# A change to a kernel

A Trainium2 kernel in raw Bass. Each change is traced through the code before it is run; then its result is given, and at the end why.

## The inputs

From the reference program:

~~~python
D_MODEL = 1024
BATCH = 1
SEQ = 256
DEPTH = 2
N_MIXERS = 2
N_RET = (DEPTH + 1) // 2
N_LRU = DEPTH // 2
RET_HEADS = D_MODEL // 256
RET_DK = 256
RET_DV = 2 * RET_DK
RET_QK_W = RET_HEADS * RET_DK
RET_V_W = RET_HEADS * RET_DV
RET_CHUNK = 128
ROPE_BASE = 10000.0
LRU_WIDTH = 1536
LRU_BLOCK = 256
LRU_BLOCKS = LRU_WIDTH // LRU_BLOCK
LRU_CONV = 4
LRU_C = 8.0
D_FF = ((8 * D_MODEL // 3 + 255) // 256) * 256
NORM_EPS = 1e-6
DEPTH_2 = 1
GRID_W = 64
CTX_LEN = 256
D_SSD = D_MODEL
SSD_HEADDIM = 64
SSD_HEADS = D_SSD // SSD_HEADDIM
SSD_GROUPS = 4
SSD_HEADS_PER_GROUP = SSD_HEADS // SSD_GROUPS
SSD_STATE = 128
CONV_W = 5
CHUNK = 128
CONV_DIM = D_SSD + 2 * SSD_GROUPS * SSD_STATE
D_FOURIER = D_MODEL // 2
FOURIER_GROUPS = 4
FOURIER_CH = D_FOURIER // FOURIER_GROUPS
D_MIX = D_SSD + D_FOURIER
D_PROJ = D_SSD + CONV_DIM + 2 * SSD_HEADS + D_FOURIER
N_EXPERT_GROUPS = 4
EXPERTS_PER_GROUP = 8
N_EXPERTS = N_EXPERT_GROUPS * EXPERTS_PER_GROUP
TOP_K_INNER = 2
def setup_inputs(seed=0):
    out = dict(first_inputs(seed))
    for name, value in second_inputs(seed + 1).items():
        if name != "x":
            out[name + "_2"] = value
    return out
def setup_inputs(seed=0):
    import zlib
    import numpy as np
    out = dict(_drawn_inputs(seed))
    spreads = {}
    factors = {'lru_gate_b': 14.461,
     'ctx_2': 4.232,
     'norm1_2': 2.885,
     'conv_b_2': 8.0,
     'd_skip_2': 200.0,
     'ssd_norm_2': 3.546,
     'b_rg_2': 21.957,
     'b_re_2': 18.345,
     'norm2_2': 3.251}
    for name, (base, spread) in spreads.items():
        noise = np.random.default_rng([zlib.crc32(name.encode()), seed]).standard_normal(out[name].shape)
        drawn = base * np.exp(spread * noise) if base else spread * noise
        out[name] = jnp.asarray(drawn.astype(out[name].dtype))
    for name, factor in factors.items():
        out[name] = (out[name] * factor).astype(out[name].dtype)
    return out
~~~

## The kernel

This version passes the check below. Parts that the changes do not touch are left out, as marked.

~~~python
from contextlib import ExitStack
import numpy as np
import concourse.bass as bass
from concourse import mybir
F32 = mybir.dt.float32
F32R = mybir.dt.float32r
I32 = mybir.dt.int32
ALU = mybir.AluOpType
ACT = mybir.ActivationFunctionType
AX_X = mybir.AxisListType.X
P = 128
T = 256
D = 1024
KD = D // P
# ... lines 15 to 18 left out
KL = LW // P
LCONV = 4
LPAD = LCONV - 1
FF = 2816
KF = FF // P
# ... lines 24 to 37 left out
BPC = 8
# ... lines 39 to 42 left out
STAT, MODB = 6, 7
# ... lines 44 to 91 left out
TILE, _seq = {}, []
# ... lines 93 to 109 left out
_tiles("ffn_in0", 2 * KF // 2)
# ... lines 111 to 117 left out
_tiles("lru_out", 4)
_mod(4)
_tiles("ffn_in1", 2 * KF // 2)
# ... lines 121 to 164 left out
    TILE[_item] = _n
# ... lines 166 to 168 left out
SCATTER_BANKS = GATHER0[0], STAT, MODB, _last
# ... lines 170 to 173 left out
def two_blocks(nc, a, out):
    ctx = ExitStack()
    with ctx:
# ... lines 177 to 184 left out
        ps = ctx.enter_context(nc.psum_tensor("ps", [P, 8, 512], F32))
# ... lines 186 to 188 left out
        ones = sb("ones", [P, P])
# ... lines 190 to 201 left out
        a_all = sb("a_lat", [P, T])
        wdt = sb("wdt", [P, KD, ND])
        HM = sb("HM", [P, 2 * KD, T])
        SQ = sb("SQ", [P, KD, T])
        work = sb("work", [P, 13888])
        spare = sb("spare", [P, 6 * FE])
        a_lat = a_all[0:ND, :]
# ... lines 209 to 212 left out
        lnb, rstd = lr2[:, 0, :], lr2[:, 1, :]
# ... lines 214 to 221 left out
        def col(name, i=0, n=1, rows=P):
            return vec[0:rows, VOFF[name][0] + i:VOFF[name][0] + i + n]
# ... lines 224 to 233 left out
        in_hi, in_lo = over("HM", KD * T, "in_hi", KD, T), over("SQ", 0, "in_lo", KD, T)
        hid_hi, hid_lo = over("work", 0, "hid_hi", KF, T), over("work", KF * T, "hid_lo", KF, T)
# ... lines 236 to 251 left out
        upad, uc, gy, li = at(0, KL, LPAD + T), at(3108, KL, T), at(6180, KL, T), at(9256, KL, T)
        la = at(0, KL, T)
        lr_tail = at(12328, KL - KD, T)
        sp4, nsp4 = small[:, 96:96 + KL], small[:, 108:108 + KL]
        lsp = at(120, 3, KL, of=small)
        half_bias = small[:, 504:504 + 2 * KL]
        go_hi, go_lo = over("work", 0, "go_hi", KL, T), over("work", 9256, "go_lo", KL, T)
# ... lines 259 to 264 stand in the diff
        b_ctx = at(4608, KB, T)
        def xs_both(m):
            lo, hi = m % 4 * T, 1536 + m * T
            return at(lo, 2, hi - lo)[:, :, 0:T]
        xs_tok, b_tok = at(5632, 4, D), at(9728, 2, KB * P)
# ... lines 270 to 279 left out
        xw = cut(ring[SLOT[DENSE - 1]][:, :], 4, D)
# ... lines 281 to 297 left out
        t_raw = at(2048, 2, D, of=flat_hm)
# ... lines 299 to 305 left out
        last_sq = [(csil_flat, wdt_flat), (a_all[:, :], at(9480, T)), (at(7432, T), at(7688, T)), (at(7944, T), at(8200, T))]
# ... lines 307 to 320 left out
        s = {n: sem(n) for n in (
            "ld_vec", "ld_gain", "half_hi", "half_lo", "rtok_full", "rtok_ready", "g_ready", "gate_hi", "gate_lo",  "ld_glob", "ld_ret", "ld_ssd", "ld_ctx", "ld_wdt", "ld_wfour", "ld_route", "four_hi_ready", "y_hi_ready", "y_lo_ready", "dev_ready", "rtk_ready",
# ... lines 323 to 325 left out
            "th_ready", "lsq_arg", "lsq_ready", "g_done", "go_hi_ready", "go_ready", "mod_full", "wt_ready", "ctx_sum", "ctx_full", "ctx_rstd", "ctx_v", "ctx_w", "ctx_hi_ready", "ctx_lo_ready", "coef_ready", "wdt_hi_ready", "wdt_lo_ready", "center_ready", "x_mod",
# ... lines 327 to 332 left out
        def await_room(pe, t):
            if t >= ROT:
                pe.wait_ge(bank_read[t % ROT], t // ROT)
        def await_full(eng, t):
            eng.wait_ge(bank_full[t % ROT], t // ROT + 1)
        def await_read(eng, t):
            eng.wait_ge(bank_read[t % ROT], t // ROT + 1)
        def chunks_by(name, j):
# ... lines 341 to 343 left out
            if name == "ret_out" or name.startswith("ffn_out"):
                return min(first + -(-2 * (j + 1) * (KV if name == "ret_out" else KF) // BPC) + 2, CHUNK_AT["mix_out"][0])
# ... lines 346 to 356 left out
        OUTPUTS = ("ret_out", "ffn_out0", "lru_out", "ffn_out1")
        NORMS = [("ret", 0), ("x", 0), ("ffn", 0), ("x", 1), ("lru", 0), ("x", 2), ("ffn", 1), ("x", 3), ("v", 0), ("h", 0),
                 ("h", 1)]
        def await_norm(eng, n):
            kind, i = NORMS[n]
            if kind == "ffn":
                await_read(eng, TILE[f"ffn_in{i}", KF - 1])
# ... lines 364 to 482 left out
        def _(pool):
            steps = [0]
            def settle(x):
                x.then_inc(s["pool_step"], 1)
                steps[0] += 1
                pool.wait_ge(s["pool_step"], steps[0])
            def sum_squares(i):
                for j in range(1, 4):
                    pool.wait_ge(s["sq_ready"], 4 * i + j + 1)
                    settle(pool.tensor_tensor(out=sq2[:, 0:2, :], in0=sq2[:, 0:2, :], in1=sq2[:, 2 * j:2 * j + 2, :],
                                              op=ALU.add))
                pool.tensor_tensor(out=sq2[:, 0, :], in0=sq2[:, 0, :], in1=sq2[:, 1, :], op=ALU.add).then_inc(
                    s["sum_ready"], 1)
            rstd2 = rstd[:, :].unsqueeze(1).to_broadcast([P, 2, T])
# ... lines 497 to 500 left out
            pool.dma_start(iota[:, :], a["glob"][:, 0:CAP]).then_inc(s["ld_glob"], 16)
            pool.dma_start(ident[:, :], a["glob"][:, CAP:CAP + P]).then_inc(s["ld_glob"], 16)
            pool.dma_start(upper[:, :], a["glob"][:, CAP + P:CAP + 2 * P]).then_inc(s["ld_glob"], 16)
# ... lines 504 to 531 stand in the diff
            sum_squares(4)
            pool.wait_ge(s["mod_full"], len(MOD_GROUPS))
            pool.dma_start(wr[0], a["wroute"][:, 0:4, :]).then_inc(s["ld_route"], 16)
            pool.dma_start(wfour, a["wfour"].rearrange("p (a b) n -> p a (b n)", a=2)).then_inc(s["ld_wfour"], 16)
# ... lines 536 to 539 left out
            for h in range(SH):
# ... lines 541 to 543 left out
                cg = c_lat[:, h // 4:h // 4 + 1, :].to_broadcast([P, 2, T])
                pool.tensor_tensor(out=cut(ce_at[h % 4], 2, T), in0=cut(act2[:, h % 2, :], 2, T), in1=cg, op=ALU.mult).then_inc(
                    s["ce_ready"], 1)
            for j in (1, 2):
                pool.wait_ge(s["sq_ready"], 4 * 6 + j + 1)
                settle(pool.tensor_tensor(out=SQ[:, 0:2, :], in0=SQ[:, 0:2, :], in1=SQ[:, 2 * j:2 * j + 2, :], op=ALU.add))
            pool.tensor_tensor(out=SQ[:, 0, :], in0=SQ[:, 0, :], in1=SQ[:, 1, :], op=ALU.add).then_inc(s["sum_ready"], 1)
        @block.tensor
        def _(pe):
# ... lines 553 to 559 left out
            def mm(o, l, r, start, stop, inc=None):
                i = pe.matmul(o, l, r, start=start, stop=stop)
                if left:
                    assert inc is None
                    i.then_inc(left.pop(), 1)
                elif inc is not None:
                    i.then_inc(inc, 1)
                return i
            def gemm(name, tile, mtiles, ktiles, src, ready=None, cols=T, per=2, first_block=0, first_tile=0):
                for m in range(mtiles):
                    t = TILE[tile, first_tile + m // per]
                    if m % per == 0:
                        await_room(pe, t)
# ... lines 573 to 592 left out
            def split_gemm(name, mtiles, ktiles, hi, lo, ready=None, tile=None, first_m=0, unit=weights):
                for m in range(first_m, mtiles):
                    t = TILE[tile or name, m // 2]
                    if m % 2 == 0:
                        await_room(pe, t)
                    for c in range(ktiles):
                        b = m * ktiles + c
                        if b % BPU == 0:
                            unit(name, b // BPU)
                        n = CHUNK_AT[name][0] + b // BPC
                        if b % BPC == 0:
                            chunk_begin(n)
                        if m == 0 and ready is not None:
                            ready(c)
                        wh, wl = (w[:, b % BPC * P:(b % BPC + 1) * P] for w in (part_hi(n), part_lo(n)))
                        o = bank(t)[:, (m % 2) * T:(m % 2 + 1) * T]
                        mm(o, wh, hi[:, c, :], c == 0, False)
                        mm(o, wh, lo[:, c, :], False, False)
                        mm(o, wl, hi[:, c, :], False, c == ktiles - 1,
                           bank_full[t % ROT] if c == ktiles - 1 and m % 2 == 1 else None)
            def outer_gemm(name, i, after):
                for c in range(KD):
                    n = CHUNK_AT[name][0] + c
                    if c * BPC % BPU == 0 and (i or c):
                        weights(name, c * BPC // BPU)
# ... lines 618 to 622 left out
                    for m in range(BPC):
                        if n == 0 and m == BPC // 2:
                            chunk_begin(0)
                        t = TILE["g" if name == "ret_g" else name, m // 2]
                        if c == 0 and m % 2 == 0:
                            await_room(pe, t)
                        wh, wl = (w[:, m * P:(m + 1) * P] for w in (part_hi(n), part_lo(n)))
                        o = bank(t)[:, (m % 2) * T:(m % 2 + 1) * T]
                        mm(o, wh, in_hi[:, c, :], c == 0 and m % 2 == 0, False)
                        mm(o, wh, in_lo[:, c, :], False, False)
                        mm(o, wl, in_hi[:, c, :], False, c == KD - 1 and m % 2 == 1,
                           bank_full[t % ROT] if c == KD - 1 and m % 2 == 1 else None)
                    after(c)
            def mod_rows(group):
# ... lines 637 to 642 left out
                await_room(pe, t)
# ... lines 644 to 651 left out
            def mod_cols(group):
# ... lines 653 to 655 left out
                fold = cut(col("fold", 0, 4), 2, 2)
# ... lines 657 to 659 left out
            def norm_sums(squares, bk=STAT):
                for j in range(4):
                    squares(j)
                    for c in (2 * j, 2 * j + 1):
                        mm(ps[:, bk, 0:T], ones[:, :], SQ[:, c, :], c == 0, c == KD - 1,
# ... lines 665 to 667 left out
            def output_sums(i):
                pe.wait_ge(s["osum_ready"], i + 1)
                mm(ps[:, STAT, 0:T], ones[:, :], SQ[:, 0, :], True, False)
                pe.wait_ge(s["osq_ready"], 4 * i + 4)
                for c in (KD - 2, KD - 1):
                    mm(ps[:, STAT, 0:T], ones[:, :], SQ[:, c, :], False, c == KD - 1,
                       s["stats_full"] if c == KD - 1 else None)
            def next_input(i, name, groups):
                if i:
                    chunk_end()
                    output_sums(i - 1)
                for u in groups:
                    mod_rows(u)
                def after(c):
# ... lines 682 to 687 stand in the diff
                outer_gemm(name, i, after)
            def turned(t, srcs, last=True):
                for n, src in enumerate(srcs):
# ... lines 691 to 694 left out
            split_gemm("ret_g", KV, KD, in_hi, in_lo, tile="g", first_m=BPC)
            pe.wait_ge(s["rstd_ready"], 1)
            for tau in range(2):
                mm(ps[:, STAT, T + tau:T + tau + 1], rstd[:, tau * P:(tau + 1) * P], ones[:, 0:1], True, True,
                   s["rtok_full"] if tau == 1 else None)
            for h in range(HEADS):
                t = TILE["v", 2 * h]
                await_room(pe, t)
                await_room(pe, t + 1)
                for c in range(KD):
# ... lines 705 to 710 left out
                    for tau in range(2):
                        xh, xl = (x[:, c, tau * P:(tau + 1) * P] for x in (in_hi, in_lo))
# ... lines 713 to 715 left out
            split_gemm("ret_q", KD, KD, in_hi, in_lo, tile="q")
            split_gemm("ret_k", KD, KD, in_hi, in_lo, tile="k")
            def scores(h):
                t = TILE[f"s{h}", 0]
                await_room(pe, t)
# ... lines 721 to 726 left out
            def values(h):
# ... lines 728 to 730 left out
                await_room(pe, t0)
                mm(bank(t0), sT[:, h % 2, 0:P], v[:, 0, h * DV:(h + 1) * DV], True, True, bank_full[t0 % ROT])
                await_room(pe, t1)
                mm(bank(t1), sT[:, h % 2, P:T], v[:, 0, h * DV:(h + 1) * DV], True, False)
                mm(bank(t1), sT[:, h % 2, T:T + P], v[:, 1, h * DV:(h + 1) * DV], False, True, bank_full[t1 % ROT])
            def turn_head(h):
                for tau in range(2):
                    t = TILE[f"t{h}", tau]
                    await_room(pe, t)
# ... lines 740 to 744 left out
            for step, h in ((scores, 0), (scores, 1), (values, 0), (scores, 2), (values, 1), (turn_head, 0), (scores, 3),
                            (values, 2), (turn_head, 1), (values, 3), (mod_rows, 0), (turn_head, 2), (turn_head, 3)):
                step(h)
# ... lines 748 to 758 stand in the diff
            next_input(2, "lru_u", (2,))
            split_gemm("lru_u", KL, KD, in_hi, in_lo, first_m=BPC)
            split_gemm("lru_y", KL, KD, in_hi, in_lo)
            chunk_end()
            for n in range(KL // 2):
# ... lines 764 to 766 left out
                for gate in range(2):
                    t = TILE["lru_gate", 2 * n + gate]
                    await_room(pe, t)
                    for m in range(2):
                        for c in range(2):
                            b = ((n % 3) * 2 + gate) * 4 + m * 2 + c
# ... lines 773 to 780 stand in the diff
                    pe.wait_ge(s["g_done"], 1)
# ... lines 782 to 792 stand in the diff
                        chunk_begin(ch)
                    wh, wl = (x[:, b % BPC * P:(b % BPC + 1) * P] for x in (part_hi(ch), part_lo(ch)))
                    last = n == 2 and c == 3 and m % 2 == 1
                    mm(o, wh, go_hi[:, 4 * n + c, :], False, False)
# ... lines 797 to 800 left out
            next_input(3, "ffn_in1", (4,))
# ... lines 802 to 808 left out
            split_gemm("ctx_b", 2, KD, ctx_hi, ctx_lo, unit=lambda name, i: weights("ssd_b", 0))
            mod_cols(5)
            split_gemm("ctx_b", 3, KD, ctx_hi, ctx_lo, first_m=2)
            pe.wait_ge(s["sum_ready"], 5)
            mm(ps[:, STAT, 0:T], ones[:, :], sq2[:, 0, :], True, True, s["stats_full"])
            split_gemm("ctx_b", KB, KD, ctx_hi, ctx_lo, first_m=3)
# ... lines 815 to 822 left out
            def both(m):
                t, n = TILE["ssd_xs", m], CHUNK_AT["ssd_xs"][0] + m
                await_room(pe, t)
# ... lines 826 to 830 left out
                if m == 0:
# ... lines 832 to 836 left out
                    for c in range(KD):
                        pe.wait_ge(s["in_lo_ready"], KD * 4 + c + 1)
                        wh, wl = (w[:, c * P:(c + 1) * P] for w in (part_hi(n), part_lo(n)))
                        mm(o[:, T:2 * T], wh, in_hi[:, c, :], False, False)
                        mm(o[:, T:2 * T], wh, in_lo[:, c, :], False, False)
                        mm(o[:, T:2 * T], wl, in_hi[:, c, :], False, c == KD - 1,
                           bank_full[t % ROT] if c == KD - 1 else None)
                    return
                for c in range(KD):
# ... lines 846 to 848 left out
                    mm(o[:, T:2 * T], wh, in_hi[:, c, :], False, False)
                    mm(o[:, T:2 * T], wh, in_lo[:, c, :], False, False)
                    mm(o[:, 0:T], wl, ctx_hi[:, c, :], False, False)
                    mm(o[:, T:2 * T], wl, in_hi[:, c, :], False, c == KD - 1, bank_full[t % ROT] if c == KD - 1 else None)
            def turn(m):
                pe.wait_ge(s["wt_ready"], KB // 2 + m + 1)
                t = TILE["turn", m]
                await_room(pe, t)
                x = xs_both(m)
                turned(t, [x[:, n, tau * P:(tau + 1) * P] for n in range(2) for tau in range(2)])
            def turn_b(j):
                pe.wait_ge(s["wt_ready"], j + 1)
                t = TILE["turn_b", j]
                await_room(pe, t)
                turned(t, [b_ctx[:, 2 * j + n, tau * P:(tau + 1) * P] for tau in range(2) for n in range(2)])
            await_room(pe, TILE["ssd_dt", 0])
# ... lines 865 to 867 left out
            for m in range(KX):
                both(m)
                if m == 0:
                    steps_of(1, in_hi, in_lo)
# ... lines 872 to 875 left out
            for j in range(KB // 2):
                split_gemm("ssd_b", 2 * j + 2, KD, in_hi, in_lo, first_m=2 * j, unit=lambda name, i: release("ssd_xs", 1))
                turn(KX - TURN_LAG + j)
            await_unit(pe, UNIT_AT["ssd_c", 0])
            split_gemm("ssd_c", KB, KD, in_hi, in_lo, unit=lambda name, i: release("ssd_b", 0))
            def dft_in(g):
                t = TILE["dft", 3 * g]
                await_room(pe, t)
# ... lines 884 to 888 left out
            def dft_tokens(g):
                t = TILE["dft", 3 * g + 1]
                await_room(pe, t)
# ... lines 892 to 896 left out
            def dft_out(g):
                t = TILE["dft", 3 * g + 2]
                await_room(pe, t)
# ... lines 900 to 902 left out
            def gate_tile(j):
                split_gemm("ssd_z", 2 * j + 2, KD, in_hi, in_lo, first_m=2 * j)
            split_gemm("ssd_f", FG, KD, in_hi, in_lo)
# ... lines 906 to 911 left out
            await_room(pe, t)
# ... lines 913 to 924 left out
            await_room(pe, t)
            for c in range(KD):
                mm(bank(t)[:, 0:NR], mod[:, 3 * KD + c, 0:1].to_broadcast([P, P]), wr[c // 4][:, c % 4, :], c == 0,
# ... lines 928 to 937 left out
            def carried_states():
# ... lines 939 to 942 left out
                for g in range(SG_):
                    t = TILE["state", g]
                    await_room(pe, t)
# ... lines 946 to 964 left out
            def four_first(j):
                await_room(pe, TILE["mix_out", j])
# ... lines 967 to 974 left out
            for kind, i in head_order():
# ... lines 976 to 981 left out
                elif kind == "cb":
                    t = TILE["cb", i]
                    await_room(pe, t)
# ... lines 985 to 987 left out
                elif kind == "row":
                    t = TILE["row", i]
                    await_room(pe, t)
# ... lines 991 to 996 left out
                else:
                    t = TILE["y", i]
                    await_room(pe, t)
# ... lines 1000 to 1029 left out
            for j in (2, 3):
                await_room(pe, TILE["mix_out", j])
            n_outer = KD * (FG + 2)
            for b in range(KD * (KX + FG)):
# ... lines 1034 to 1048 left out
                if c == KX - 1 and m % 2 == 1 and m > 1:
                    if m == 3:
                        await_room(pe, TILE["route", 0])
# ... lines 1052 to 1063 left out
            for half in range(2):
                for tau in range(2):
                    tt = TILE["t_tok", 2 * half + tau]
                    await_room(pe, tt)
                    turned(tt, [X[:, 4 * half + c, tau * P:(tau + 1) * P] for c in range(4)])
            t = TILE["route", 1]
            await_room(pe, t)
# ... lines 1071 to 1123 left out
            with pe.Fori(0, n_rounds) as r:
                def one_pair(p, b=0):
# ... lines 1126 to 1180 left out
                    if last:
                        for _ in range(WARM_END):
                            mm(ps[:, UP_BANK, 0:T], ones[:, :], spare[:, 0:T], True, True)
# ... lines 1184 to 1192 left out
                    def columns(w, c, lo, n):
                        return lambda e, dh: w[:, (2 * e + c % 2) * D + dh * 512 + lo:(2 * e + c % 2) * D + dh * 512 + lo + n]
# ... lines 1195 to 1220 left out
                    for done in range(4):
                        pe.wait_ge(s["last_sq_ready"], r * 4 + (done + 1))
                        for c in range(2):
                            lo = (2 * done + c) % 4 * CAP
                            mm(ps[lo:lo + CAP, Y_BANK, 0:T], ones[:, 0:CAP], last_sq[done][c], done < 2, done > 1,
# ... lines 1226 to 1234 left out
            mm(ps[:, GATE_BANK, 0:T], ones[:, :], gs, True, True, s["stats_full"])
        @block.scalar
        def _(act):
            steps = [0]
            def fn(o, i, f, inc=None, **kw):
                x = act.activation(o, i, f, **kw)
                if inc is not None:
                    x.then_inc(inc, 1)
                return x
            def settle(x):
                x.then_inc(s["act_step"], 1)
                steps[0] += 1
                act.wait_ge(s["act_step"], steps[0])
# ... lines 1248 to 1256 left out
            def load_norm_tables():
                act.preload_act_table_set(NORM_TABLES)
            def inv_rms(n, bk=STAT, loaded=False, copies=1):
                if not loaded:
                    load_norm_tables()
# ... lines 1262 to 1264 left out
                settle(fn(lnb[:, :], ps[:, bk, 0:T], ACT.Ln, scale=1.0 / (copies * D), bias=col("eps")))
                fn(rstd[:, :], lnb[:, :], ACT.Exp, s["rstd_ready"], scale=-0.5)
# ... lines 1267 to 1269 left out
            def next_input(i, name, groups):
# ... lines 1271 to 1274 left out
                for j in range(4):
                    for c in (2 * j, 2 * j + 1):
# ... lines 1277 to 1280 left out
                        fn(in_hi[:, c, :], X[:, c, :], ACT.Identity, s["in_hi_ready"], scale=col("norm_g", 2 * i * KD + c))
# ... lines 1282 to 1286 left out
                for u in groups:
                    mod_read(u)
                weights_hi(first + KD)
# ... lines 1290 to 1295 stand in the diff
                read(TILE["mod", i], act2[:, i % 2, :])
            def mixer_out(name, before=None):
                for j in range(4):
# ... lines 1299 to 1301 left out
                    if j == 3:
                        load_norm_tables()
# ... lines 1304 to 1331 left out
            def input_hi(i):
                for c in range(KD):
                    act.wait_ge(s["h_ready"], KD * i + c + 1)
                    fn(in_hi[:, c, :], H[:, c, :], ACT.Copy, s["in_hi_ready"])
                act.wait_ge(s["in_lo_ready"], KD * (i + 1))
            act.wait_ge(s["ones_set"], 1)
            fn(small[:, 501:502], ones[:, 0:1], ACT.Identity)
# ... lines 1339 to 1341 left out
            fn(csil[:, :, 0:2], cut(col("c", 0, 2 * KD), KD, 2), ACT.Silu, s["csil_ready"])
# ... lines 1343 to 1346 left out
            for j in range(8):
                h, tau = divmod(j, 2)
                weights_hi(chunks_by("ret_v", h))
                if j == 0:
                    act.wait_ge(s["rtok_ready"], 1)
                    act.wait_ge(s["lsp_dve"], 1)
                    fn(lsp[:, 0, :], lsp[:, 0, :], ACT.Exp, s["lsp_act"], scale=-1.0)
                if j == 2:
                    act.wait_ge(s["lsp_dve"], 2)
                    fn(lsp[:, 2, :], lsp[:, 1, :], ACT.Ln, s["lsp_act"])
                read(TILE["v", j], v[:, tau, h * DV:(h + 1) * DV], ACT.Identity, scale=rtok[:, tau:tau + 1])
# ... lines 1358 to 1366 left out
            def deviation(h):
                for j in (2 * h, 2 * h + 1):
                    act.wait_ge(s["omv_ready"], j + 1)
                    fn(osd[:, j:j + 1], omv[:, j, 1:2], ACT.Sqrt, s["osd_ready"], bias=col("eps"))
# ... lines 1371 to 1374 left out
            next_input(1, "ffn_in0", (1,))
            def context_hi(j):
                act.wait_ge(s["ctx_v"], j + 1)
                act.wait_ge(s["coef_ready"], 1)
                for c in (2 * j, 2 * j + 1):
                    fn(cx[:, c, :], cx[:, c, :], ACT.Identity, s["ctx_w"], scale=coef[:, 0, c:c + 1], bias=mod[:, c, 1:2])
                act.wait_ge(s["ctx_w"], 2 * j + 2)
                for c in (2 * j, 2 * j + 1):
                    fn(ctx_hi[:, c, :], cx[:, c, :], ACT.Copy, s["ctx_hi_ready"])
# ... lines 1384 to 1396 stand in the diff
            ffn(0)
            next_input(2, "lru_u", (2,))
            act.wait_ge(s["pads_zero"], 1)
            def first_tap(j):
                act.wait_ge(s["pool_ready"], j + 1)
                for i in (2 * j, 2 * j + 1):
                    fn(uc[:, i, :], upad[:, i, 0:T], ACT.Identity, s["tap_ready"], scale=col("lconv_w", i), bias=col("lconv_b", i))
# ... lines 1404 to 1422 left out
            def gate_tiles(n):
                for gate in range(2):
                    t = TILE["lru_gate", 2 * n + gate]
                    await_full(act, t)
                    for m in range(2):
                        i = 2 * n + m
                        o = (r_tiles(i) if gate == 0 else li[:, i:i + 1, :]).rearrange("p a b -> p (a b)")
                        fn(o, bank(t)[:, m * T:(m + 1) * T], ACT.Tanh, bank_read[t % ROT] if m == 1 else None,
                           scale=0.5, bias=half_bias[:, gate * KL + i:gate * KL + i + 1])
            def decays(k):
                await_read(act, TILE["lru_gate", 4 * k])
                await_read(act, TILE["lru_gate", 4 * k + 2])
                for i in range(4 * k, 4 * k + 4):
                    fn(la[:, i, :], r_tiles(i)[:, 0, :], ACT.Exp, s["a_ready"] if i % 4 == 3 else None,
                       scale=nsp4[:, i:i + 1], bias=nsp4[:, i:i + 1])
                act.wait_ge(s["a_ready"], k + 1)
                for i in range(4 * k, 4 * k + 4):
                    fn(r_tiles(i)[:, 0, :], r_tiles(i)[:, 0, :], ACT.Tanh, s["th_ready"] if i % 4 == 3 else None,
                       scale=sp4[:, i:i + 1], bias=sp4[:, i:i + 1])
            def root(k):
                act.wait_ge(s["lsq_arg"], k + 1)
                u4 = uc[:, 4 * k:4 * k + 4, :].rearrange("p a b -> p (a b)")
                fn(u4, u4, ACT.Sqrt, s["lsq_ready"], scale=0.25)
            def third_hi(k):
                act.wait_ge(s["g_done"], k + 1)
                fn(go_hi[:, 4 * k:4 * k + 4, :], uc[:, 4 * k:4 * k + 4, :], ACT.Copy, s["go_hi_ready"])
            lo0 = CHUNK_AT["lru_out"][0]
# ... lines 1450 to 1453 left out
            gate_tiles(2)
            root(0)
            gate_tiles(3)
# ... lines 1457 to 1468 stand in the diff
            mixer_out("lru_out", lambda j: weights_hi(lo0 + 7 + j))
            next_input(3, "ffn_in1", (4,))
            ffn(1)
# ... lines 1472 to 1480 left out
            def center(t, dsts, kinds):
                await_full(act, t)
                for n, (o, m) in enumerate(zip(dsts, kinds)):
                    fn(o, bank(t)[:, n * T:(n + 1) * T], ACT.Identity, s["center_ready"], scale=col("conv_w", CPAD * 16 + m),
                       bias=col("conv_b", m))
            def center_both(m):
                t = TILE["ssd_xs", m]
                await_full(act, t)
                fn(xs_both(m), cut(bank(t), 2, T), ACT.Identity, s["center_ready"], scale=col("conv_w", CPAD * 16 + m),
                   bias=col("conv_b", m))
# ... lines 1491 to 1511 left out
            for c in range(KD):
                act.wait_ge(s["scaled_ready"], c + 1)
                fn(SQ[:, c, :], SQ[:, c, :], ACT.Identity, s["x_mod"], scale=coef[:, 1, c:c + 1], bias=mod[:, c, 0:1])
                if c:
                    act.wait_ge(s["x_mod"], c)
                    fn(in_hi[:, c - 1, :], SQ[:, c - 1, :], ACT.Copy, s["in_hi_ready"])
# ... lines 1518 to 1520 left out
            fn(in_hi[:, KD - 1, :], SQ[:, KD - 1, :], ACT.Copy, s["in_hi_ready"])
# ... lines 1522 to 1524 left out
            for m in range(KX):
# ... lines 1526 to 1531 left out
                if m == 4:
                    act.wait_ge(s["dt_dve"], 1)
                    fn(dtb, dtb, ACT.Exp, s["dt_act"], scale=-1.0)
                    fn(elog, col("a_log", rows=ND), ACT.Exp, s["dt_act"])
                if m == 5:
                    act.wait_ge(s["dt_dve"], 2)
                    fn(dta, dtc, ACT.Ln, s["dt_act"])
# ... lines 1539 to 1567 left out
            fn(dtc[:, 0, :], dtc[:, 0, :], ACT.Exp, s["dt_act"])
# ... lines 1569 to 1605 left out
            for h in range(SH):
# ... lines 1607 to 1615 left out
                if h % 2 == 0:
                    for j in range(2):
                        mid = T - j * P
                        fn(dm[:, j * 384:j * 384 + mid], bank(t)[:, j * P:T], ACT.Relu, scale=-1.0, bias=tok6[:, j, h:h + 1])
                        fn(dm[:, j * 384 + mid:(j + 1) * 384], bank(t)[:, T:T + (j + 1) * P], ACT.Relu,
                           s["rl_ready"] if j else None, scale=-1.0, bias=tok6[:, j, SH + h:SH + h + 1])
# ... lines 1622 to 1663 left out
            def gathered(par, first, bk, count, upto):
                act.wait_ge(s["gath_full"], upto)
                for c in range(first, first + count):
                    fn(xg[:, par, c, :], ps[:, bk, c * PAIR:(c + 1) * PAIR], ACT.Identity, s["xg_ready"],
                       scale=coef[:, 2, c:c + 1], bias=mod[:, 3 * KD + c, 0:1])
# ... lines 1669 to 1672 left out
            with act.Fori(0, n_rounds) as r:
                def one_pair(p, b=0):
# ... lines 1675 to 1686 left out
                    if not last:
                        act.wait_ge(s["y_full"], pair * 4 + 4)
                        fn(yp[:, :], ps[:, Y_BANK, :], ACT.Copy, scale=gcol).then_inc(s["yp_ready"], 4)
# ... lines 1690 to 1709 left out
        def _(dve):
            steps = [0]
            def settle(x):
                x.then_inc(s["dve_step"], 1)
                steps[0] += 1
                dve.wait_ge(s["dve_step"], steps[0])
# ... lines 1716 to 1808 left out
            def gain_of(i):
                return lambda c: col("norm_g", i * KD + c)
            dve.memset(ones[:, :], 1.0).then_inc(s["ones_set"], 1)
# ... lines 1812 to 1821 left out
            ap = col("a_param", 0, KL)
# ... lines 1823 to 1830 left out
            ts(rtok, ps[:, STAT, T:T + 2], 1.0 / P, MUL, inc=s["rtok_ready"])
# ... lines 1832 to 1840 left out
            ts(half_bias, col("lgate_b", 0, 2 * KL), 0.5, MUL)
# ... lines 1842 to 1894 left out
            next_input(1, "ffn_in0")
            def modulated(lo, hi):
                bm = col("b_mod", lo, hi - lo).unsqueeze(2).to_broadcast([P, hi - lo, 2])
                return tt(mod[:, lo:hi, :], ps[:, MODB, 2 * lo:2 * hi].rearrange("p (a b) -> p a b", b=2), bm, ADD)
            def modulation():
                settle(modulated(0, 5 * KD))
                for n, (part, which, gain) in enumerate(((4, 0, "norm2"), (1, 0, "norm1"), (1, 1, "norm1"))):
                    stt(coef[:, 2 - n, :], mod[:, part * KD:(part + 1) * KD, which], 1.0, col(gain, 0, KD), ADD, MUL,
                        s["coef_ready"] if n == 2 else None)
            def ffn(layer):
                for j in range(KF // 2):
                    tg, tu = TILE[f"ffn_in{layer}", 2 * j], TILE[f"ffn_in{layer}", 2 * j + 1]
                    hid, hi = cut(act2[:, j % 2, :], 2, T), hid_hi[:, 2 * j:2 * j + 2, :]
                    weights_lo(chunks_by(f"ffn_in{layer}", 2 * j))
                    if layer and j == 2:
                        modulation()
                    if j == 0:
                        dve.wait_ge(s["mod_full"], 2 if layer == 0 else 5)
                        dve.wait_ge(s["rstd_ready"], 4 * layer + 3)
                    await_full(dve, tg)
                    tt(hid, cut(bank(tg), 2, T), rstd2, MUL, bank_read[tg % ROT])
                    weights_lo(chunks_by(f"ffn_in{layer}", 2 * j + 1))
# ... lines 1917 to 1919 left out
                    dve.wait_ge(s["silu_ready"], KF // 2 * layer + j + 1)
# ... lines 1921 to 1923 left out
                output_squares(1 + 2 * layer, lambda j: weights_lo(chunks_by(f"ffn_out{layer}", j)))
                weights_lo(chunks_by(f"ffn_out{layer}", 3))
# ... lines 1926 to 1929 left out
            for i in range(KL):
                weights_lo(first + min(count, 10 + (5 * i + 4) // 4))
                dve.wait_ge(s["tap_ready"], i + 1)
                wk = [col("lconv_w", kk * KL + i) for kk in range(LCONV)]
                for kk in range(1, LCONV):
                    x = stt(uc[:, i, :], upad[:, i, kk:kk + T], wk[kk], uc[:, i, :], MUL, ADD,
                            s["uc_ready"] if kk == LCONV - 1 else None)
                    if kk < LCONV - 1:
# ... lines 1938 to 1947 stand in the diff
                stt(four(uc, k), four(uc, k), 1.0, r_tiles(4 * k, 4), ADD, MUL, s["lsq_arg"])
            def scans(k):
                dve.wait_ge(s["lsq_ready"], k + 1)
                settle(tt(four(li, k), four(li, k), four(uc, k), MUL))
                for i in range(4 * k, 4 * k + 4):
                    x = dve.tensor_tensor_scan(uc[:, i, :], la[:, i, :], li[:, i, :], 0.0, MUL, ADD)
                settle(x)
                if k == 0:
                    dve.wait_ge(s["gy_ready"], KL // 2)
                tt(four(uc, k), four(uc, k), four(gy, k), MUL, s["g_done"])
            def third_lo(k):
                dve.wait_ge(s["go_hi_ready"], k)
# ... lines 1960 to 1972 stand in the diff
            weights_lo(lo0 + 6)
            output_squares(2, lambda j: weights_lo(lo0 + 7 + j))
            weights_lo(lo0 + 10)
            next_input(3, "ffn_in1")
# ... lines 1977 to 1979 left out
            def taps(t, dsts, srcs, kinds, step=None):
                order = [kk for kk in range(CONV) if kk != CPAD]
                for kk in order if step is None else order[step:step + 1]:
                    d = kk - CPAD
                    lo, hi = max(0, -d), T - max(0, d)
                    for n, (o, x, m) in enumerate(zip(dsts, srcs, kinds)):
                        o2 = o[..., lo:hi]
                        last = kk == order[-1] and n == len(dsts) - 1
                        i = stt(o2, x[..., lo + d:hi + d], col("conv_w", kk * 16 + m), o2, MUL, ADD,
# ... lines 1989 to 2018 left out
            for c in range(KD):
# ... lines 2020 to 2022 left out
                tt(in_lo[:, c, :], SQ[:, c, :], in_hi[:, c, :].bitcast(F32), SUB, s["in_lo_ready"])
# ... lines 2024 to 2028 left out
            for m in range(KX):
                taps_both(m)
                weights_lo(s0 + 8 + m)
                if m == 1:
                    await_full(dve, t_dt)
                    ts(dtx, cut(bank(t_dt)[0:ND, :], 2, T), col("dt_bias", rows=ND), ADD, inc=bank_read[t_dt % ROT])
# ... lines 2035 to 2055 left out
            for half in range(2):
# ... lines 2057 to 2063 left out
                settle(ts(dst, fw, col("forward", rows=ND), MUL))
                settle(stt(dst, bw, col("backward", rows=ND), dst, MUL, ADD))
# ... lines 2066 to 2082 left out
            for d in range(2):
                for tau in range(2):
                    w16 = tok6[:, 4 + tau, d * SH:(d + 1) * SH].unsqueeze(2).to_broadcast([P, SH, SP_])
# ... lines 2086 to 2089 left out
            tt(shift_bias, bank(t)[:, 0:NR], col("b_route", 0, NR), ADD, bank_read[t % ROT])
            for half in range(2):
                gain = coef[:, 2, 4 * half:4 * half + 4].unsqueeze(2).to_broadcast([P, 4, NR])
                tt(wr[half], wr[half], gain, MUL)
            for g in range(FG):
                if g == 2:
                    dve.wait_ge(s["xw_ready"], 4)
                    for d, x in ((0, xf), (1, xb)):
                        for tau in range(2):
                            w16 = tok6[:, 2 + tau, d * SH:(d + 1) * SH].unsqueeze(2).to_broadcast([P, SH, SP_])
# ... lines 2100 to 2104 left out
            def y_out(pair):
# ... lines 2106 to 2108 left out
                stt(yx, yx, col("d_skip", pair), bank(t)[:, 0:T], MUL, ADD, bank_read[t % ROT])
# ... lines 2110 to 2407 left out
    for layer in range(2):
# ... lines 2409 to 2464 left out
~~~

## The check

Each version is built for the chip and then run in the instruction-level simulator with its race detector on. The run must end, and the outputs must be finite and agree with the reference within bounds. A version can fail by a data race, a semaphore race, a deadlock, NaN or inf, wrong values, a read of memory that it has not written, or a refusal by the build. The simulator fills memory that was never written with NaN and refuses most reads of bytes that still belong to an earlier tile. The race detector takes semaphore waits and drains, with what follows from them, as order. Queue order serves between TensorE's matmuls and transposes, except in the row-tile case below; on another engine it does not order a compute instruction's write after an earlier compute instruction's read, whatever the distance. It also counts as data races, when nothing orders them, two engines on one PSUM bank and 32-partition quadrant, reads included; two matmuls from different row tiles of one tiling mode into one bank and quadrant; and two Pool instructions in which different Q7 cores both read or both write the same 16 partitions, the cores being counted from each operand's start partition. A wait on an engine's compute instruction covers its earlier compute instructions. Most reads of SBUF or PSUM bytes last written under another tensor's name are refused, padding included.

## Change 1, to the kernel above

~~~diff
--- before.py
+++ after.py
@@ -259,6 +259,7 @@
         def r_tiles(i, n=1):
             return M[:, i:i + n, :] if i < KD else lr_tail[:, i - KD:i - KD + n, :]
         sqc, cx = at(11264, KD, T), at(0, KD, T, of=flat_cst)
+        ctx_rstd = a_all[:, :]
         ctx_hi, ctx_lo = over("work", 11264, "ctx_hi", KD, T), over("cst", 0, "ctx_lo", KD, T)
         wdt_hi, wdt_lo = over("work", 1024, "wdt_hi", KD, ND), over("work", 1280, "wdt_lo", KD, ND)
         xs_lat, b_lat, c_lat = at(1536, KX, T), at(3584, KB, T), at(4608, KB, T)
@@ -504,28 +505,28 @@
             pool.dma_start(wdt[:, :, :], a["wdt"]).then_inc(s["ld_wdt"], 16)
             pool.wait_ge(s["sum_ready"], 2)
             pool.dma_start(cx, a["ctx"]).then_inc(s["ld_ctx"], 16)
+            pool.wait_ge(s["ld_ctx"], 16)
+            for j in range(4):
+                await_read(pool, TILE["ffn_in0", 3 + 2 * j])
+                c2, q2 = cx[:, 2 * j:2 * j + 2, :], sqc[:, 2 * j:2 * j + 2, :]
+                settle(pool.tensor_tensor(out=q2, in0=c2, in1=c2, op=ALU.mult))
+                if j:
+                    settle(pool.tensor_tensor(out=sqc[:, 0:2, :], in0=sqc[:, 0:2, :], in1=q2, op=ALU.add))
+            pool.tensor_tensor(out=sqc[:, 0, :], in0=sqc[:, 0, :], in1=sqc[:, 1, :], op=ALU.add).then_inc(s["ctx_sum"], 1)
             pool.wait_ge(s["rstd_ready"], 5)
             for j in range(KL):
                 await_read(pool, TILE["lru_u", j] if j < KL // 2 else TILE["lru_y", j - KL // 2])
                 v = upad[:, 2 * j:2 * j + 2, LPAD:] if j < KL // 2 else gy[:, 2 * j - KL:2 * j - KL + 2, :]
                 pool.tensor_tensor(out=v, in0=v, in1=rstd2, op=ALU.mult).then_inc(s["pool_ready"], 1)
-            pool.wait_ge(s["ld_ctx"], 16)
-            for j in range(4):
-                await_read(pool, TILE["ffn_in1", (3, 5, 7, 8)[j]])
-                c2, q2 = cx[:, 2 * j:2 * j + 2, :], sqc[:, 2 * j:2 * j + 2, :]
-                settle(pool.tensor_tensor(out=q2, in0=c2, in1=c2, op=ALU.mult))
-                if j:
-                    settle(pool.tensor_tensor(out=sqc[:, 0:2, :], in0=sqc[:, 0:2, :], in1=q2, op=ALU.add))
-            pool.tensor_tensor(out=sqc[:, 0, :], in0=sqc[:, 0, :], in1=sqc[:, 1, :], op=ALU.add).then_inc(s["ctx_sum"], 1)
             def context_lo(j):
                 pool.wait_ge(s["ctx_hi_ready"], 2 * j + 2)
                 pool.tensor_tensor(out=ctx_lo[:, 2 * j:2 * j + 2, :], in0=cx[:, 2 * j:2 * j + 2, :],
                                    in1=ctx_hi[:, 2 * j:2 * j + 2, :].bitcast(F32), op=ALU.subtract).then_inc(s["ctx_lo_ready"], 1)
             pool.wait_ge(s["ctx_rstd"], 1)
             for j in range(4):
-                await_read(pool, TILE["ffn_in1", 13 + 2 * j])
+                await_read(pool, TILE["ffn_in1", 5 + 2 * j])
                 c2 = cx[:, 2 * j:2 * j + 2, :]
-                pool.tensor_tensor(out=c2, in0=c2, in1=lnb.unsqueeze(1).to_broadcast([P, 2, T]), op=ALU.mult).then_inc(s["ctx_v"], 1)
+                pool.tensor_tensor(out=c2, in0=c2, in1=ctx_rstd.unsqueeze(1).to_broadcast([P, 2, T]), op=ALU.mult).then_inc(s["ctx_v"], 1)
                 if j:
                     context_lo(j - 1)
             context_lo(3)
@@ -682,6 +683,9 @@
                     if c == 5:
                         pe.wait_ge(s["sum_ready"], i + 1)
                         mm(ps[:, STAT, 0:T], ones[:, :], sq2[:, 0, :], True, True, s["stats_full"])
+                        if i == 2:
+                            pe.wait_ge(s["ctx_sum"], 1)
+                            mm(ps[:, STAT, T:2 * T], ones[:, :], sqc[:, 0, :], True, True, s["ctx_full"])
                     if c == 6:
                         for u in groups:
                             mod_cols(u)
@@ -748,11 +752,7 @@
             split_gemm("ret_out", KD, KV, sg_hi, sg_lo, lambda c: pe.wait_ge(s["gate_lo"], 2 * (c // 4 + 1)))
             next_input(1, "ffn_in0", (1,))
             def ffn(layer):
-                split_gemm(f"ffn_in{layer}", 22, KD, in_hi, in_lo, first_m=BPC)
-                if layer:
-                    pe.wait_ge(s["ctx_sum"], 1)
-                    mm(ps[:, STAT, T:2 * T], ones[:, :], sqc[:, 0, :], True, True, s["ctx_full"])
-                split_gemm(f"ffn_in{layer}", 2 * KF, KD, in_hi, in_lo, first_m=22)
+                split_gemm(f"ffn_in{layer}", 2 * KF, KD, in_hi, in_lo, first_m=BPC)
                 split_gemm(f"ffn_out{layer}", KD, KF, hid_hi, hid_lo,
                            lambda c: pe.wait_ge(s["hid_ready"], KF // 2 * layer + c // 2 + 1))
             ffn(0)
@@ -773,8 +773,6 @@
                             mm(bank(t)[:, m * T:(m + 1) * T], w[:, b * P:(b + 1) * P], uc[:, 2 * n + c, :], c == 0,
                                c == 1, bank_full[t % ROT] if m == 1 and c == 1 else None)
             mod_rows(3)
-            for m in range(0, KD, 2):
-                await_room(pe, TILE["lru_out", m // 2])
             for n in range(3):
                 w = weights("lru_out", n)
                 if n == 0:
@@ -782,11 +780,13 @@
                 else:
                     pe.wait_ge(s["go_ready"], n)
                 for b in range(4 * KD):
-                    c, m = (b // KD, b % KD) if n < 2 else (b % 4, b // 4)
+                    c, m = (b // KD, b % KD) if n == 1 else (b % 4, b // 4)
                     t = TILE["lru_out", m // 2]
                     o = bank(t)[:, m % 2 * T:(m % 2 + 1) * T]
                     if n == 0:
-                        mm(o, w[:, b * P:(b + 1) * P], uc[:, c, :], c == 0 and m % 2 == 0, False)
+                        if c == 0 and m % 2 == 0:
+                            await_room(pe, t)
+                        mm(o, w[:, (c * KD + m) * P:(c * KD + m + 1) * P], uc[:, c, :], c == 0 and m % 2 == 0, False)
                         continue
                     ch = CHUNK_AT["lru_out"][0] + 4 * (n - 1) + b // BPC
                     if b % BPC == 0:
@@ -1290,6 +1290,10 @@
                 if i == 0:
                     act.wait_ge(s["ld_vec"], 16)
                 inv_rms(2 * i, loaded=i > 0)
+                if i == 2:
+                    act.wait_ge(s["ctx_full"], 1)
+                    settle(fn(ctx_rstd, ps[:, STAT, T:2 * T], ACT.Ln, scale=1.0 / D, bias=col("eps")))
+                    fn(ctx_rstd, ctx_rstd, ACT.Exp, s["ctx_rstd"], scale=-0.5)
             def mod_read(i):
                 if i >= 2:
                     act.wait_ge(s["mod_full"], i - 1)
@@ -1384,13 +1388,8 @@
             def ffn(layer):
                 for j in range(KF // 2):
                     weights_hi(chunks_by(f"ffn_in{layer}", 2 * j))
-                    if layer and j == 7:
-                        load_norm_tables()
-                        act.wait_ge(s["ctx_full"], 1)
-                        settle(fn(lnb, ps[:, STAT, T:2 * T], ACT.Ln, scale=1.0 / D, bias=col("eps")))
-                        fn(lnb, lnb, ACT.Exp, s["ctx_rstd"], scale=-0.5)
-                    if layer and j >= 7:
-                        context_hi(j - 7)
+                    if layer and 5 <= j < 9:
+                        context_hi(j - 5)
                     await_read(act, TILE[f"ffn_in{layer}", 2 * j])
                     fn(act2[:, j % 2, :], act2[:, j % 2, :], ACT.Silu, s["silu_ready"])
                 mixer_out(f"ffn_out{layer}", lambda j: weights_hi(chunks_by(f"ffn_out{layer}", j)))
@@ -1457,12 +1456,12 @@
             decays(1)
             gate_tiles(4)
             gate_tiles(5)
+            root(1)
             decays(2)
             mod_read(3)
+            third_hi(1)
             weights_hi(lo0 + 2)
-            root(1)
             root(2)
-            third_hi(1)
             weights_hi(lo0 + 3)
             third_hi(2)
             weights_hi(lo0 + 6)
@@ -1938,10 +1937,11 @@
                         settle(x)
             def four(v, n):
                 return v[:, 4 * n:4 * n + 4, :]
-            def arguments(k):
+            def gated_inputs(k):
                 await_read(dve, TILE["lru_gate", 4 * k + 1])
                 await_read(dve, TILE["lru_gate", 4 * k + 3])
                 settle(stt(four(li, k), four(li, k), 1.0, four(uc, k), ADD, MUL))
+            def arguments(k):
                 dve.wait_ge(s["a_ready"], k + 1)
                 settle(tt(four(uc, k), four(la, k), four(la, k), MUL))
                 dve.wait_ge(s["th_ready"], k + 1)
@@ -1960,13 +1960,16 @@
                 tt(go_lo[:, 4 * k:4 * k + 4, :], four(uc, k), go_hi[:, 4 * k:4 * k + 4, :].bitcast(F32), SUB, s["go_ready"])
             lo0 = CHUNK_AT["lru_out"][0]
             dve.wait_ge(s["uc_ready"], KL)
+            gated_inputs(0)
             arguments(0)
             scans(0)
+            gated_inputs(1)
             arguments(1)
+            gated_inputs(2)
+            scans(1)
             arguments(2)
+            third_lo(1)
             weights_lo(lo0 + 2)
-            scans(1)
-            third_lo(1)
             weights_lo(lo0 + 3)
             scans(2)
             third_lo(2)
~~~

### Trace

1. The diff hunk by hunk.
- `ctx_rstd = a_all[:, :]`, a new [128,256] view.
- Pool: the squaring of `cx` into `sqc` moves from `ffn_in1` tiles 3, 5, 7, 8 to `ffn_in0` tiles 3, 5, 7, 9, ahead of the `lru_u` scaling. The multiply by rstd reads `ctx_rstd` instead of `lnb`, and awaits tiles 5, 7, 9, 11.
- PE `next_input`: at `c == 5` with `i == 2`, a second matmul into `ps[:, STAT, T:2*T]`, incrementing `ctx_full`.
- PE `ffn`: the split at m=22 and the old `ctx_full` matmul go.
- PE `lru_out`: room is awaited per tile, and n=0 iterates m outer, c inner.
- ScalarE `next_input`: Ln and Exp of the context into `ctx_rstd` when `i == 2`. `ffn`: `context_hi` runs at j=5..8.
- ScalarE: `root(1)` goes before `decays(2)`, and `third_hi(1)` before `weights_hi(lo0 + 2)`.
- VectorE: `arguments` splits off `gated_inputs`; the order of scans and arguments changes.

2. `sqc` earlier: are its bytes free? `sqc = at(11264, KD, T)` covers work words 11264..13311. In `ffn(0)`, `hid_hi` takes 0..5631 and `hid_lo` 5632..11263, so they end exactly where `sqc` starts. The first square waits for `await_read(pool, TILE["ffn_in0", 3])`, which follows all matmuls of `ret_out` on PE. The next tenants are `li` (9256..12327) and `lr_tail` (12328..13351). ScalarE fills them in `gate_tiles` after `await_full` of `lru_gate` tiles, whose matmuls follow the PE read of `sqc[:, 0, :]`; TensorE matmuls complete in program order. ScalarE has also waited for `ctx_full`. The bytes are written under the `work` name by Pool before they are read. What lived there in the retention stage is partly in left-out lines.

3. Pool order. `ld_ctx` is awaited at 16 directly after its DMA. Each `settle` waits for the Pool instruction before the next reads it, and the last add increments `ctx_sum` to 1. PE waits for 1. Pool needs only `ffn_in0` reads here, which precede `next_input(2)`, so no cycle arises.

4. `ctx_rstd` on `a_all`. Its printed other users are `a_lat` and `last_sq`, both in later stages. ScalarE writes with Ln, settles, then Exp increments `ctx_rstd`; Pool waits for 1 before reading. In `context_hi(0)` at j=5, `ctx_v` 1 needs the read of tile 5, VectorE's trip j=2. The last, j=8, needs tile 11, VectorE's trip j=5. `context_lo(0)` comes after `ctx_v` 2 and waits for `ctx_hi_ready` 2, which needs only `ctx_v` 1. `coef_ready` comes from `modulation()` at VectorE's j=2. No cycle.

5. The added matmul in `next_input(2)`. The PE stream at c=5 is: `pe.wait_ge(s["sum_ready"], 3)`; `mm(ps[:, STAT, 0:T], ones, sq2[:, 0, :], True, True, s["stats_full"])`; `pe.wait_ge(s["ctx_sum"], 1)`; `mm(ps[:, STAT, T:2 * T], ones, sqc[:, 0, :], True, True, s["ctx_full"])`. Both outputs lie in bank 6 over all 128 partitions: columns 0..255 and 256..511.
ScalarE runs `inv_rms(4, loaded=True)`, whose Ln reads `ps[:, bk, 0:T]` with `bk=STAT`, and only after that call does it execute `act.wait_ge(s["ctx_full"], 1)`. Is the Ln ordered against the second matmul?

6. Ordered after it? The Ln's input is announced by `stats_full`, incremented by the first matmul; covering earlier PE instructions does not cover the later one. The `ctx_full` wait stands behind the Ln. Ordered before it? Between the two matmuls PE waits only for `ctx_sum`, which Pool raised from squares made in `ffn(0)`; Pool's chain up to there contains nothing of this Ln. No wait for `rstd_ready` 5 is there. The wait lines inside `inv_rms` (1262 to 1264) are left out, but the visible `ctx_full` wait after the call would be redundant if they held one.

7. Does it count, with disjoint columns? The Trainium skill's PSUM page says TensorE writing and ScalarE reading the same bank and 32-partition quadrant at once raise a collision even at disjoint columns, and that safety goes by bank × quadrant. The check counts the pair as a data race. Elsewhere the kernel closes just this: before writing `ps[:, STAT, T + tau:...]`, PE has `pe.wait_ge(s["rstd_ready"], 1)`. In the old place, after m=22 of `ffn_in1`, tile 8's room and earlier reads separated the matmul from any reader of STAT. The suspicion stands, since `ctx_sum` will normally be long satisfied and the matmul follows the statistics matmul immediately.

8. Accumulation bits: the second matmul's start clears bits of the bank, but the first sum was finished with stop, and the data stay. The values themselves would be right.

9. `lru_out` n=0: b=0 gives c=0, m=0, room for tile 0, start; b=4 gives c=0, m=1, no start, overwriting since bits are clear; b=8 gives m=2, room for tile 1; b=31 gives c=3, m=7. The weight index `c * KD + m` keeps the old layout. Rooms depend on gate or mod reads by ScalarE, which need nothing from `lru_out`.

10. The LRU reorder. ScalarE's `root(1)` waits for `lsq_arg` 2, from `arguments(1)`, which needs `a_ready` 2 from `decays(1)` earlier. `gated_inputs(2)` needs gate tiles 9 and 11, read before `root(1)`. `scans(1)` needs `lsq_ready` 2; `arguments(2)` needs `decays(2)`, after `root(1)`. `third_hi(1)` needs `g_done` 2 from `scans(1)`. Its `go_hi` words 1024..2047 replace `la` group 1, already read by the scans. `third_lo(1)` writes 10280..11303, `li` group 1, also finished. `gated_inputs(2)` touches 11304 upward. These close.

11. Ranking: the one finding is the bank 6 conflict between the context matmul on PE and ScalarE's Ln of the statistics in `next_input(2)`. It does not depend on the schedule, because no semaphore path joins the two. The forecast is a data race.

Verdict before the run: it fails with a data race (chance of passing: 7 in 100).

### Result

The version failed with a data race.

~~~text
PsumBankConflict: PSUM bank conflict (core 0): Activation READ(ps) and the earlier PE WRITE(ps) both use PSUM bank 6, partitions 0-31, and nothing orders them: the earlier instruction is PE instruction #3200 and engine Activation is only synchronized with PE instructions through #3199.
Prior Instruction I-4216 :  PE Matmult wait:S[ctx_sum]>=1 out=[dt.float32@ps_set+3328:[[4096, 128], [1, 256]]] in=[dt.float32@work_set+11264:[[13888, 128], [1, 256]], dt.float32@ones_set:[[128, 128], [1, 128]]] start_tensor_calc=True stop_tensor_calc=True tile_size=(128, 128) tile_position=(0, 0)  update:S[ctx_full]++1
Current Instruction I-11209 : ACT Activation wait:S[x_ready]>=16 out=[dt.float32@lr2_set:[[512, 128], [1, 256]]] in=[dt.float32@ps_set+3072:[[4096, 128], [1, 256]], dt.float32@vec_set+402:[[425, 128], [1, 1]], 0.0009765625, 0] func=ActivationFunctionType.Ln  update:S[act_step]++1
~~~

## Trying a fix

Steps 5 to 7 found it: PE instruction #3200, the `ctx_full` matmul at ps+3328, against ScalarE's Ln at ps+3072, both in bank 6. ScalarE is ordered only through #3199. The `ctx_full` wait has to precede `inv_rms`, leaving PE's stream unblocked.

~~~diff
--- before.py
+++ after.py
@@ -1290,7 +1290,8 @@
                 if i == 0:
                     act.wait_ge(s["ld_vec"], 16)
+                if i == 2:
+                    act.wait_ge(s["ctx_full"], 1)
                 inv_rms(2 * i, loaded=i > 0)
                 if i == 2:
-                    act.wait_ge(s["ctx_full"], 1)
                     settle(fn(ctx_rstd, ps[:, STAT, T:2 * T], ACT.Ln, scale=1.0 / D, bias=col("eps")))
                     fn(ctx_rstd, ctx_rstd, ACT.Exp, s["ctx_rstd"], scale=-0.5)
~~~

Both bank 6 matmuls now precede the first Ln, and the second Ln follows on the same engine. PE issues the context matmul right after the `stats_full` one and needs only `ctx_sum`, which Pool raises from `ffn_in0` reads, so the earlier wait adds no cycle. The remaining risk is a hidden second fault: an unprinted user of `a_all` or of the `sqc` words, or the reordered LRU steps. Chance of passing: 77 in 100.

The patched version passed the check.

The pass confirms that moving the `ctx_full` wait ahead of `inv_rms` cures the race, and that no second fault showed in the `a_all` placement or the reordered LRU steps, though no run tested those hunks alone; the patched version was not run on a chip. It gives up the overlap of the statistics Ln with the context sum: `rstd_ready` 5 now depends on `ctx_sum`. The wait did not have to move there: a PE wait for `rstd_ready` 5 before the context matmul would also order it after the Ln, since the Exp that raises that count follows the settled Ln. That mend was not run.

## Why change 1 failed

The deciding rule, in the check and in the Trainium skill's PSUM page, goes by bank and 32-partition quadrant. Before the change the context matmul waited on `ctx_sum`, raised after Pool awaited `ffn_in1` tiles 3, 5, 7 and 8. VectorE's `ffn(1)` waits for `rstd_ready` 7 before its first tile, so the last Ln on `STAT` was done. The page measures such collisions on trn2 as wrong reads and error 1004, so a chip run would be exposed; not run.

The trace in hindsight. The forecast was right, and steps 5 to 7 decided it.

Step 7 misplaces the old matmul: "after m=22 of `ffn_in1`, tile 8's room and earlier reads separated the matmul". That call ended at m=21, tile 10. The printed lines show the separation through `ctx_sum`, behind Pool's `await_read` up to tile 8 and so behind VectorE's wait for `rstd_ready` 7; whether the room waits also gave it depends on `ROT`, whose value is left out.

Step 6 left lines 1262 to 1264 open. The message settles them: nothing there made ScalarE wait for the context matmul. Step 2's earlier tenants of `sqc` rested partly on left-out lines; the patched version keeps that placement and passes.

To carry over. When a matmul is moved next to another engine's read or write of the same PSUM bank and 32-partition quadrant, check that waits order one access after the other, directly or through other engines, even if the columns are disjoint; a completion semaphore of the previous matmul does not cover the next one.
